# A change to a kernel

A Trainium2 kernel in Tile. Each change is traced through the code before it is run; then its result is given, and at the end why.

## The inputs

From the reference program:

~~~python
D_MODEL = 1024
BATCH = 1
SEQ = 512
DEPTH = 2
GRID_W = 64
EPS = 1e-6
A_HEADS = 8
A_KV_HEADS = 2
A_HEAD_DIM = 64
A_GROUP = A_HEADS // A_KV_HEADS
A_BLOCK = 128
ROPE_THETA = 10000.0
ROPE_FREQS = A_HEAD_DIM // 4
DN_HEADS = 8
DN_DK = 64
DN_DV = 64
DN_CONV_W = 5
DN_CHUNK = 64
D_FF = 2816
FFN_CONV_W = 3
N_BRANCH = 2
A_Q = A_HEADS * A_HEAD_DIM
A_KV = A_KV_HEADS * A_HEAD_DIM
DN_QK = DN_HEADS * DN_DK
DN_V = DN_HEADS * DN_DV
SPLIT_SIZES = (A_Q, A_KV, A_KV, DN_QK, DN_QK, DN_V, 2 * DN_HEADS, 2 * DN_HEADS, DN_V, N_BRANCH * D_MODEL)
N_IN = A_Q + 2 * A_KV + 2 * DN_QK + 2 * DN_V + 4 * DN_HEADS + N_BRANCH * D_MODEL
HEAD_DIM = 64
Q_BLOCK = 128
NSA_HEADS = 8
NSA_KV_GROUPS = 2
NSA_CMP_LEN = 32
NSA_CMP_STRIDE = 16
NSA_CMP_HIDDEN = 128
NSA_SEL_LEN = 64
NSA_SEL_TOPK = 16
NSA_WINDOW = 512
FORCE_SCORE = 1e9
NSA_WIDTH = NSA_HEADS * HEAD_DIM
NSA_KV_WIDTH = NSA_KV_GROUPS * HEAD_DIM
FOX_HEADS = 8
FOX_WIDTH = FOX_HEADS * HEAD_DIM
MEM_LEN = 256
MEM_HEADS = 4
def setup_inputs(seed=0):
    out = dict(first_inputs(seed))
    for name, value in second_inputs(seed + 1).items():
        if name != "x":
            out[name + "_2"] = value
    return out
def setup_inputs(seed=0):
    import zlib
    import numpy as np
    out = dict(_drawn_inputs(seed))
    spreads = {}
    factors = {'q_norm_g': 8.0,
     'k_norm_g': 8.0,
     'norm_g_2': 4.244,
     'mem_norm_g_2': 8.0,
     'nsa_q_norm_2': 8.0,
     'nsa_k_norm_2': 8.0,
     'cmp_pe_k_2': 8.0,
     'cmp_pe_v_2': 5.955,
     'fox_q_norm_2': 8.0,
     'fox_k_norm_2': 8.0,
     'mem_q_norm_2': 8.0,
     'mem_k_norm_2': 8.0}
    for name, (base, spread) in spreads.items():
        noise = np.random.default_rng([zlib.crc32(name.encode()), seed]).standard_normal(out[name].shape)
        drawn = base * np.exp(spread * noise) if base else spread * noise
        out[name] = jnp.asarray(drawn.astype(out[name].dtype))
    for name, factor in factors.items():
        out[name] = (out[name] * factor).astype(out[name].dtype)
    return out
~~~

## The kernel

This version passes the check below. Parts that the changes do not touch are left out, as marked.

~~~python
from collections import deque
import numpy as np
import concourse.bass as bass
from concourse import mybir
F32 = mybir.dt.float32
F32R = mybir.dt.float32r
BF16 = mybir.dt.bfloat16
I32 = mybir.dt.int32
AF = mybir.ActivationFunctionType
ALU = mybir.AluOpType
AX = mybir.AxisListType
PSUM = bass.MemoryType.PSUM
DRAM = bass.MemoryType.DRAM
LAG = [61, 156, 40]
QUEUE = mybir.DependencyInfo(mybir.DependencyClass.NoSync, mybir.DependencyReason.DATA)
# ... lines 16 to 23 left out
def _const_arrays():
# ... lines 25 to 35 left out
    for b in range(4):
        for part in range(2):
            for half in range(2):
                deca[32 * b + 2 * half + part, 64 * half : 64 * half + 64] = 1.0
# ... lines 40 to 51 left out
    for hh in range(4):
        for par in range(2):
            for base in (0, 32):
                selp[base + 2 * hh + par, hh, 64 * par : 64 * par + 64] = 1.0
# ... lines 56 to 75 left out
_CONSTS = _const_arrays()
_COFF, _o = {}, 0
for _k, _v in _CONSTS.items():
    _COFF[_k] = (_o, _v.shape[1])
    _o += _v.shape[1]
def bc(ap, n):
    u = ap.unsqueeze(len(ap.shape))
    return u.to_broadcast(list(ap.shape) + [n])
def bch(ap, n, axis):
    u = ap.unsqueeze(axis)
    s = list(ap.shape)
    s.insert(axis, n)
    return u.to_broadcast(s)
class Net:
    def __init__(self, tc, I, consts, out):
        self.tc, self.nc, self.I, self.out = tc, tc.nc, I, out
        self.consts = consts
        nc = tc.nc
        self.V, self.G, self.S, self.PE = nc.vector, nc.gpsimd, nc.scalar, nc.tensor
        self.n = 0
        self._ctx = []
        self.bg, self.debt, self.after = [], 0.0, None
        self.aid, self.share = (0.0, 0.0), [0.0, 0.0]
        self.last, self.behind, self.begun, self.pin = deque(maxlen=LAG[0]), False, False, 0
    def pool(self, name, **kw):
        cm = self.tc.tile_pool(name=name, **kw)
        p = cm.__enter__()
        return p, cm
    def gpool(self, name, **kw):
        p, cm = self.pool(name, **kw)
        self._ctx.append(cm)
        return p
    def close(self):
        self.pgc.__exit__(None, None, None)
        for cm in reversed(self._ctx):
            cm.__exit__(None, None, None)
    def share_banks(self, on):
        self.flush()
        self.pgc.__exit__(None, None, None)
        self.pg, self.pgc = self.pool("pg", bufs=1 if on else 3, space=PSUM)
        self.ps = ((self.pg, "as"), (self.pg, "at")) if on else ((self.pa, "pa"), (self.pt, "pt"))
    def t(self, pool, shape, tag, dtype=F32, bufs=None):
        self.n += 1
        kw = {} if bufs is None else {"bufs": bufs}
        return pool.tile(list(shape), dtype, name=f"{tag}_{self.n}", tag=tag, **kw)
# ... lines 121 to 138 left out
    def need(self, name):
        while any(n == name for n, _ in self.bg):
            self.step()
    def lead(self, gens, amid=True):
        norm = self.g_end_norm()
        steps = [g for g, n in gens for _ in range(n)]
# ... lines 145 to 147 left out
        for i, g in enumerate(steps):
# ... lines 149 to 151 left out
        for _ in norm:
            pass
        self.after = None
        self.led = [g for g, _ in gens]
# ... lines 156 to 170 left out
                return e.value if also else e.value[0]
    @staticmethod
    def weave(*streams):
        at = [0.0] * len(streams)
        out = [None] * len(streams)
        live = set(range(len(streams)))
        while live:
            k = min(live, key=lambda i: (at[i] / streams[i][1], i))
            try:
                c = next(streams[k][0])
                at[k] += c
                yield c
            except StopIteration as e:
                out[k] = e.value
                live.discard(k)
        return out
# ... lines 187 to 192 stand in the diff
        if not self.behind:
            self.last.append(ins.ins.name)
        elif self.last:
            self.tc.add_manual_dep(ins.ins, self.last[self.pin], QUEUE, reason="behind the foreground")
        return ins
    def tr(self, out, in_):
        k = in_.shape[0]
        return self.pe(self.PE.transpose(out, in_, self.ident[0:k, 0:k]))
    def tt(self, out, a, b, op, eng=None):
        return (eng or self.V).tensor_tensor(out, a, b, op)
    def stt(self, out, a, s, b, op0, op1):
        return self.V.scalar_tensor_tensor(out, a, s, b, op0, op1)
    def act(self, out, in_, f=AF.Copy, **kw):
        return self.S.activation(out, in_, f, **kw)
    def split(self, hi, lo, src, scale=None):
        if scale is None:
            self.act(hi, src)
            self.tt(lo, src, hi.bitcast(F32), ALU.subtract)
        else:
            self.act(hi, src, AF.Copy, scale=scale)
            self.stt(lo, src, scale, hi.bitcast(F32), ALU.mult, ALU.subtract)
    def rsqrt(self, y, v, post=1.0):
# ... lines 215 to 220 left out
        for it in range(3):
            self.tt(a, b, b, ALU.mult)
            self.stt(a, a, -0.5, v, ALU.mult, ALU.mult)
            last = it == 2
            self.stt(y if last and post == 1.0 else b, a, 1.5, b, ALU.add, ALU.mult)
# ... lines 226 to 252 left out
    def setup(self):
        nc, I = self.nc, self.I
# ... lines 255 to 259 left out
        self.pa = self.gpool("pa", bufs=2, space=PSUM)
        self.pt = self.gpool("pt", bufs=2, space=PSUM)
        self.po = self.gpool("po", bufs=1, space=PSUM)
        self.pg, self.pgc = self.pool("pg", bufs=3, space=PSUM)
        self.ps = (self.pa, "pa"), (self.pt, "pt")
# ... lines 265 to 284 left out
        for k, name in enumerate(("norm_mix_g", "norm_ffn_g", "norm_g_2", "mem_norm_g_2")):
# ... lines 286 to 290 left out
        r3 = [self.t(ld, [88, 128], f"r3_{l}_{k}") for l in range(DEPTH) for k in range(2)]
# ... lines 292 to 309 left out
    def col_pieces(self, o, pieces):
        for r, nrow in pieces:
            ps = self.t(self.pt, [128, T], "pt")
            self.tr(ps[:, 0:nrow], r[0:nrow, :])
            self.V.tensor_copy(self.cols[:, o : o + nrow], ps[:, 0:nrow])
            o += nrow
    def row(self, pool, name, l, n, part=0, tag=None):
        a = self.t(pool, [128, n], tag or "r_" + name, bufs=None if tag else 1)
        src = self.I[name][l]
        if len(src.shape) == 2:
            src = src[part] if src.shape[1] == n else src.rearrange("a b -> (a b)")
        self.nc.sync.dma_start(a, src.unsqueeze(0).to_broadcast([128, n]))
        return a
    def wload(self, w, k0, nk, cols):
        nc_ = sum(n for _, n in cols)
        st = self.t(self.wp, [128, 512], "st", bufs=3)
        st, wh, wl = (
            a[:, 0 : nk * nc_].rearrange("p (k n) -> p k n", k=nk)
            for a in (st, self.t(self.wp, [128, 512], "wh", F32R), self.t(self.wp, [128, 512], "wl", F32R))
        )
        o = 0
        for c0, n in cols:
            src = w[k0 * 128 : (k0 + nk) * 128, c0 : c0 + n].rearrange("(k p) n -> p k n", p=128)
            self.nc.sync.dma_start(st[:, :, o : o + n], src)
# ... lines 334 to 337 left out
        eng = None
        if self.share[k] >= 1.0:
            self.share[k] -= 1.0
            eng = self.G
        self.tt(wl, st, wh.bitcast(F32), ALU.subtract, eng)
        return wh, wl
    def g_fm(self, w, K, c0, ncols, xh, xl, evac, width=256, bank=None):
        nk = K // 128
        for cc in range(0, ncols, width):
# ... lines 347 to 349 left out
            ps = [bank(cc // 128 + i) if bank else self.t(self.pg, [128, T], "pg") for i in range(nf)]
# ... lines 351 to 366 left out
    def g_tm(self, w, K, c0, xh, xl, evac, ntok=NT, bank=None):
        nb = ntok // 2
        ps = [self.t(*(bank if b and bank else (self.pg, [128, T], "pg"))) for b in range(nb)]
# ... lines 370 to 385 left out
    def g_tmw(self, w, K, c0, xh, xl, evac, banks):
        ps = [self.t(p, [128, T], n) for p, n in banks]
        nk = K // 128
        for k in range(nk):
            wh, wl = self.wload(w, k, 1, [(c0, 512)])
            for t, o in enumerate(ps):
# ... lines 392 to 397 left out
        for t, o in enumerate(ps):
# ... lines 399 to 401 left out
        pa, pg = (self.pa, "pa"), (self.pg, "pg")
        return (pa, pa, (self.po, "po"), pg) if inner else (pg, pa, pa, pg)
    def g_tm32(self, w, cols, ps):
        wh, wl = self.wload(w, 0, NK, cols)
# ... lines 406 to 414 left out
        for t in range(NT):
            self.tr(ps[:, 32 * t : 32 * t + 32], d[:, 128 * t : 128 * t + 128])
# ... lines 417 to 419 left out
    def put_x(self, k, x, gcol, spill=True):
        if spill:
            self.nc.gpsimd.dma_start(self.xd[:, k, :], x)
        if gcol is None:
# ... lines 424 to 430 left out
        if self.s1 is None:
# ... lines 432 to 435 left out
    def g_end_norm(self):
        ps = self.t(self.pt, [128, T], "pt")
        for t in range(NT):
            last = self.mm(ps[:, t : t + 1], self.s1[:, 128 * t : 128 * t + 128], self.ones)
        yield last
# ... lines 441 to 446 left out
        ps = self.t(self.pt, [128, T], "pt")
        for t in range(NT):
            last = self.mm(ps[:, 128 * t : 128 * t + 128], self.rt[:, t : t + 1].to_broadcast([128, 128]), self.ident)
        yield last
        self.R = self.t(self.xp, [128, T], "R")
        self.normed = self.act(self.R, ps).ins.name
# ... lines 453 to 455 left out
    def load_x(self, kind=0, lead=None):
        ld, xi = self.xin, self.xi
        self.begin_x()
        for k in range(NK):
            ps = self.t(self.pt, [128, T], "pt")
            for t in range(NT):
                last = self.tr(ps[:, 128 * t : 128 * t + 128], xi[:, t, 128 * k : 128 * k + 128])
# ... lines 463 to 465 left out
        self.after = last
        self.late()
        self.after = None
        self.lead(lead() if lead else [], False)
        self.xinc.__exit__(None, None, None)
    def residual(self, pool, w, K, hh, hl, scale, gcol, lead=None):
        old = self.xd
        self.begin_x()
        def evac(i, ps):
# ... lines 475 to 481 left out
            self.put_x(i, xn, gcol, spill=gcol is not None)
            if gcol is None:
                self.store(pool, i, xn)
        self.gemm_fm(w, K, 0, D, hh, hl, evac)
        if gcol is not None:
            self.lead(lead() if lead else [])
    def store(self, pool, k, xn):
        ps = self.t(self.pt, [128, T], "pt")
        for t in range(NT):
            self.tr(ps[:, 128 * t : 128 * t + 128], xn[:, 128 * t : 128 * t + 128])
# ... lines 492 to 511 left out
    def ffn(self, l, gcol, lead=None):
# ... lines 513 to 516 left out
        hh = [self.t(pool, [128, T], f"hh{i}", F32R, bufs=1) for i in range(nf)]
        hl = [self.t(pool, [128, T], f"hl{i}", F32R, bufs=1) for i in range(nf)]
        for f0 in range(0, nf, 2):
# ... lines 520 to 522 left out
            for i in range(2):
# ... lines 524 to 528 left out
                self.split(hh[f0 + i], hl[f0 + i], th)
        self.residual(pool, self.I["w_down"][l], D_FF, hh, hl, 0.5, gcol, lead)
        cm.__exit__(None, None, None)
    def small(self, n, tag, bufs=4):
        return self.t(self.sm, [128, n], tag, bufs=bufs)
    def rope_table(self, pool, tag, cs, g, a, out=None):
# ... lines 535 to 544 left out
    def rope(self, pool, dst, src, tab, b, a):
        c, s = tab
        _, m, nh, _ = src.shape
# ... lines 548 to 563 left out
        for i, a in enumerate(dst):
            hs = slice(nd * i, nd * i + nd)
            self.tt(a, x[:, :, hs], y[:, :, hs], ALU.add, self.G)
    def head_ms(self, pool, ms, src, b, h0, tag="hsq", bufs=None):
        _, m, nh, d = src.shape
        sq = self.t(pool, [128, T], tag, bufs=bufs)[:, 0 : m * nh * d].rearrange("p (t h d) -> p t h d", t=m, h=nh)
        self.act(sq, src, AF.Square)
        for j in range(m):
            self.V.tensor_reduce(ms[:, m * b + j, h0 : h0 + nh], sq[:, j], AX.X, ALU.add)
    def head_r(self, r, ms, d, post, rt=None, rt2=None):
        _, nt, nh = ms.shape
        v = self.small(nt * nh, "hv", 2)
        vv = v.rearrange("p (t h) -> p t h", t=nt)
        self.tt(vv, ms, bc(rt2, nh), ALU.mult)
# ... lines 578 to 580 left out
        self.tt(r, y.rearrange("p (t h) -> p t h", t=nt), bc(rt, nh), ALU.mult)
    def scale_heads(self, x, r):
        for t in range(NT):
            self.tt(x[:, t], x[:, t], bc(r[:, t], x.shape[3]), ALU.mult, self.G)
    def bank(self, g):
        return self.t(self.pa, [128, T], "pa") if g else self.t(self.pt, [128, T], "pt")
    def heads4(self, pool, tag):
        return self.t(pool, [128, NT, 256], tag, F32R).bitcast(F32).rearrange("p t (h d) -> p t h d", h=4)
    def to_fm(self, hi, lo, srcs):
        ps = self.t(self.pt, [128, T], "pt")
        n = 128 * len(srcs)
        for t, s in enumerate(srcs):
            self.tr(ps[:, 128 * t : 128 * t + 128], s)
        self.split(hi, lo, ps[:, 0:n])
    def to_heads(self, a, srcs):
        ps = self.t(self.pt, [128, T], "pt")
        for t, s in enumerate(srcs):
            self.tr(ps[:, 128 * t : 128 * t + 128], s)
        for i in range(2):
            hs, ls = slice(64 * i, 64 * i + 64), slice(64 - 64 * i, 128 - 64 * i)
            self.split(a[i][hs], a[i][ls], ps[hs])
# ... lines 602 to 607 left out
    def g_attn(self, pool, qk, v, hd, nkeys, mult, po, first=True, last=True, causal=False, extra=None, hp=None):
        for t in range(NT):
# ... lines 610 to 614 left out
            qs = slice(128 * t, 128 * t + 128)
            more = causal or extra is not None
            for i, (a, b) in enumerate(qk):
                self.mm(ps[:, 0:n], a[:, qs], b[:, 0:n], i == 0, i == len(qk) - 1 and not more)
            if extra is not None:
                extra(ps[:, 0:n], n, not causal)
            if causal:
                self.mm(ps[:, qs], self.identb, self.negb16["neg"], False, True)
            nb = self.small(1, "anb")
            self.V.tensor_reduce(nb, ps[:, 0:n], AX.X, ALU.max, negate=True)
# ... lines 625 to 629 left out
            m = mult(t) if mult is not None else None
            if m is not None:
# ... lines 632 to 639 left out
            for j in range(n // 128):
                self.tr(pt[:, 128 * j : 128 * j + 128], p[:, 128 * j : 128 * j + 128])
            src = pt[:, 0:n].rearrange("p (j q) -> p j q", q=128)
            half = slice(128 * (t % 2), 128 * (t % 2) + 128)
            self.split(ph[:, 0 : n // 128, half], pl[:, 0 : n // 128, half], src)
            if t % 2 == 1:
                for j in range(n // 128):
                    c = 128 if causal and j == t else 0
                    cs = slice(128 * (t - 1) + c, 128 * (t + 1))
                    s, e = first and t == 1 and j == 0, last and t == NT - 1 and j == n // 128 - 1
                    if len(v[j]) == 1:
                        self.mm(po[:, cs], v[j][0], ph[:, j, c:256], s, False, True)
                        self.mm(po[0:hd, cs], v[j][0][:, 0:hd], pl[:, j, c:256], False, e, True)
                    else:
                        self.mm(po[:, cs], v[j][0], ph[:, j, c:256], s, False, True)
                        self.mm(po[:, cs], v[j][1], ph[:, j, c:256], False, False, True)
                        self.mm(po[:, cs], v[j][0], pl[:, j, c:256], False, e, True)
            yield 3.0
    def v_tiles(self, pool, ng, bufs=None):
        return self.t(pool, [128, NT, ng, 2, 64], "v", F32R, bufs=bufs)
    def split_v(self, v, t, ps):
        src = ps.rearrange("p (h d) -> p h d", d=64)
        self.split(v[:, t, :, 0], v[:, t, :, 1], src, self.rt[:, t : t + 1])
    def head_v(self, v, g):
        return [(v[:, t, g].rearrange("p u d -> p (u d)"),) for t in range(NT)]
    def g_grid_inputs(self, l, qd, kd, vd):
        w = self.I["w_in"][l]
        pool, cm = self.pool(f"gi{l}", bufs=2)
        cs = self.const(pool, "c1"), self.const(pool, "s1")
        tq = self.rope_table(pool, "tq", cs, self.row(pool, "q_norm_g", l, 64), 2)
        tk = self.rope_table(pool, "tk", cs, self.row(pool, "k_norm_g", l, 64), 2)
# ... lines 671 to 681 left out
        def evac_kv(b, ps):
# ... lines 683 to 686 left out
            kr.append(kb)
            for j in range(2):
                self.split_v(v, 2 * b + j, ps[:, j, 128:256])
        bank = self.po, [128, T], "po"
        yield from self.g_tm(w, D, 512, self.xh, self.xl, evac_kv, NT, bank)
# ... lines 692 to 695 left out
        for t in range(NT):
            for u in range(2):
                self.tt(k2[:, t, :, u, :], kr[t // 2][:, t % 2], bc(rk[:, t, :], 64), ALU.mult, self.G)
        for g in range(2):
            out(kd[:, g], [k2[:, t, g].rearrange("p u d -> p (u d)") for t in range(NT)], False)
        for c in range(2):
# ... lines 702 to 707 left out
            yield from self.g_tm(w, D, 256 * c, self.xh, self.xl, evac_q, NT, bank)
            self.head_r(rq, msq, 64, 0.125, self.rt, self.rt2)
            self.scale_heads(qb, rq)
            for i in range(2):
                src = [qb[:, t, 2 * i : 2 * i + 2, :].rearrange("p h d -> p (h d)") for t in range(NT)]
                out(qd[:, 2 * c + i], src, True)
        cm.__exit__(None, None, None)
    def g_grid_attention(self, l, pool, hp, qd, kd, vd, ad):
        for h in range(8):
            g, hs = h // 4, slice(64 * (h % 2), 64 * (h % 2) + 64)
            if h % 4 == 0:
                k = self.t(pool, [128, 2, T], "k", F32R, bufs=1)
                self.nc.gpsimd.dma_start(k, kd[:, g])
# ... lines 721 to 723 left out
            if h % 2 == 0:
                q = self.t(pool, [128, 2, T], "q", F32R)
                self.nc.gpsimd.dma_start(q, qd[:, h // 2])
# ... lines 727 to 731 left out
            self.act(a[hs], po[64:128])
            self.tt(a[hs], a[hs], po[0:64], ALU.add)
            if h % 2 == 1 and h < 7:
                self.nc.sync.dma_start(ad[:, h // 2, :], a)
        o = []
        for n in ("ph", "pl"):
            x = [self.t(hp, [128, 2, T], n, F32R) for _ in range(2)]
            o.append([x[f // 2][:, f % 2] for f in range(4)])
        self.split(o[0][3], o[1][3], a)
        for f in range(3):
            a = self.t(pool, [128, T], "p", bufs=3)
            self.nc.sync.dma_start(a, ad[:, f, :])
            self.split(o[0][f], o[1][f], a)
        return o
    def g_dn_gates(self, l, pool, ep, ip):
# ... lines 747 to 749 left out
        dtb, alog = self.row(ip, "dn_dt_bias", l, 16), self.row(ip, "dn_a_log", l, 16)
        ps = self.t(self.pa, [128, T], "pa")
        yield from self.g_tm32(w, [(2304, 32)], ps)
        ps = ps[:, 0:128].rearrange("p (t c) -> p t c", t=NT)
# ... lines 754 to 767 left out
        ps = self.t(self.pa, [128, T], "pa")
# ... lines 769 to 779 left out
        eg, eg3 = tm("eg", pool)
        self.act(eg, gc, AF.Exp)
        gr = self.t(ip, [128, T], "cva")
        ps = self.t(self.pa, [128, T], "pa")
        for d, u in ((0, "uf"), (1, "ub")):
            for t in range(NT):
                self.mm(ps[64 * d : 64 * d + 8, 128 * t : 128 * t + 128], g3[:, t, 8 * d : 8 * d + 8], U[u])
            r = slice(64 * d, 64 * d + 8)
# ... lines 788 to 794 left out
        for d in range(2):
            for part in range(2):
                src = gr[64 * d + 32 * part : 64 * d + 32 * part + 8]
                self.nc.sync.dma_start(gd[part, d].rearrange("g h n -> (g h) n"), src)
        for gg in range(2):
            for d in range(2):
                b = 32 * (2 * gg + d)
                for k in range(2):
                    src = gd[:, d, gg].rearrange("q h (t a i) -> q (h t) a i", a=2, i=64)[:, :, k]
                    dst = fb[b + 2 * k : b + 2 * k + 2].rearrange("q h (t i) -> q (h t) i", i=64)
                    self.nc.sync.dma_start(dst, src)
                    src = gd[k, d, gg].rearrange("h (t n) -> t h n", n=128)
                    self.nc.sync.dma_start(fa[b + 4 + 4 * k : b + 8 + 4 * k], src)
# ... lines 808 to 811 left out
        ps = self.t(self.pa, [128, T], "pa")
        p4 = ps[:, 0:64].rearrange("p (n d h) -> p n d h", n=8, d=2)
        for c in range(8):
            t, half = c // 2, self.blk2[:, c % 2 : c % 2 + 1].to_broadcast([128, 64])
            for par in range(2):
                for d in range(2):
                    rhs = g3[:, t, 8 * d : 8 * d + 8].rearrange("p (h b) -> p h b", b=2)[:, :, par]
                    self.mm(p4[64 * par : 64 * par + 64, c if d == 0 else 7 - c, d, :], half, rhs)
        self.act(gt, p4, AF.Exp)
        return beta3, fac, kds3, eg3, gt
    def g_dn_inputs(self, l, pool, ip, g):
# ... lines 823 to 825 left out
        for kind in range(3):
            dst = self.t(pool, [128, NT, 256], "tm" + "qkv"[kind], bufs=2)
            out["qkv"[kind]] = dst
            def evac(i, ps, kind=kind, dst=dst):
# ... lines 830 to 842 left out
                for t in range(NT):
                    self.tr(pt[:, 128 * t : 128 * t + 128], a[:, 128 * t : 128 * t + 128])
                p3 = pt.rearrange("p (t n) -> p t n", t=NT)
                self.act(dst[:, :, 128 * i : 128 * i + 128], p3, AF.Copy, scale=0.5 if kind == 2 else 1.0)
                if kind < 2:
                    sq = self.t(ip, [128, T], "cvt")
                    self.act(sq, pt, AF.Square)
                    self.V.tensor_reduce(ms[:, kind, :, 2 * i : 2 * i + 2],
                                         sq.rearrange("p (t h d) -> p t h d", t=NT, h=2), AX.X, ALU.add)
# ... lines 852 to 857 left out
        for kind in range(2):
            a = out["qkv"[kind]].rearrange("p t (h d) -> p (t h) d", d=64)
            self.tt(a, a, bc(r[:, 16 * kind : 16 * kind + 16], 64), ALU.mult)
        return out
    def g_dn_decay(self, l, pool, g, G):
        beta3, (fa, fb), kds3, eg3, gt = G
        E = [self.t(pool, [128, 4, NT, 64], "e4", bufs=4) for d in range(2)]
        for d in range(2):
            rows = slice(32 * (2 * g + d), 32 * (2 * g + d) + 12)
            mask = bch(self.negb16["negf" if d == 0 else "negb"], NT, 1)
            for h in range(0, 4, 2):
# ... lines 869 to 876 left out
                self.tt(e, e, bc(beta3[:, :, ch : ch + 2].rearrange("p t c -> p c t"), 64), ALU.mult, self.G)
                yield 1.2
        return E
    def g_dn_solve(self, l, pool, ep, sp, g, x, E):
        V = self.V
        fm = {}
        for k in "kq":
            f = self.t(sp, [128, 2, T], "fm", bufs=4)
            fm[k] = [f[:, hh] for hh in range(2)]
            for hh in range(2):
                pt = self.bank(g)
                for t in range(NT):
                    self.tr(pt[:, 128 * t : 128 * t + 128], x[k][:, t, 128 * hh : 128 * hh + 128])
                self.act(fm[k][hh], pt)
            yield 1.5
        BB = self.t(sp, [128, 2, 16, 64], "BB")
        bnb = self.t(sp, [128, 16, 64], "bnb")
        qk = self.t(pool, [128, 2, 16, 64], "qk")
# ... lines 895 to 909 stand in the diff
                    if src == "q":
                        self.tt(heads(qk[:, d], par), p3, e, ALU.mult)
                    else:
                        dst = heads(BB[:, 0] if d == 0 else bnb, par)
                        self.stt(dst, p3, -1.0, e, ALU.mult, ALU.mult)
                yield 2.5
        V.transpose(BB[:, 1].rearrange("p m n -> p (m n)"), bnb.rearrange("p m n -> p (m n)"))
        dg = self.t(ep, [128, 32, 32], "e4", bufs=4)
        L = self.t(ep, [128, 32, 32], "e4", bufs=4)
        tmp = self.t(ep, [128, 961], "e4", bufs=4)
        bb = BB.rearrange("p d m n -> p (d m) n")
        for Q in range(4):
            s = slice(32 * Q, 32 * Q + 32)
            o = 32 * (Q % 2)
            self.act(dg[s], bb[s, :, o : o + 32])
        V.transpose(L, dg.rearrange("p c r -> p r c"))
# ... lines 926 to 933 left out
        O1, O2 = (self.t(sp, [128, 32, 32], "fm", bufs=4) for _ in range(2))
# ... lines 935 to 937 left out
        for Q in range(4):
            s = slice(32 * Q, 32 * Q + 32)
# ... lines 940 to 945 left out
        ps = self.bank(g)
# ... lines 947 to 956 left out
        ps = self.bank(g)
# ... lines 958 to 964 left out
        for a in range(2):
            s = slice(64 * a, 64 * a + 32)
            V.tensor_copy(TT[s, 0, :, 32:64], p3[s])
            s = slice(64 * a + 32, 64 * a + 64)
            self.act(TT[s, 1, :, 0:32], p3[s])
        yield R1[7]
        return (TT[:, 0], TT[:, 1]), qk
    def g_dn_scan(self, l, pool, g, x, G, tt_, qk, od):
        beta3, fac, kds3, eg3, gt = G
        V = self.V
        o = od[g]
        half = [slice(0, 64), slice(64, 128)]
        S = None
        for i in range(NT):
            toks = (i, NT - 1 - i)
            kd, kes = [], []
            eng = self.G if i else V
            qps = self.bank(g)
            for d in range(2):
                t = toks[d]
                hs = slice(8 * d + 4 * g, 8 * d + 4 * g + 4)
                k4 = x["k"][:, t, :].rearrange("p (h n) -> p h n", h=4)
                q4 = x["q"][:, t, :].rearrange("p (h n) -> p h n", h=4)
                ke = self.t(pool, [128, 4, 64], f"kq{g}")
                self.tt(ke, k4, bc(eg3[:, t, hs], 64), ALU.mult, eng)
                kes.append(ke)
                b = self.t(pool, [128, 4, 64], f"kd{d}{g}", bufs=1)
                self.tt(b, k4, bc(kds3[:, t, hs], 64), ALU.mult, eng)
                kd.append(b)
                qd = self.t(pool, [128, 4, 64], f"kq{g}")
                self.tt(qd, q4, bc(eg3[:, t, hs], 64), ALU.mult, eng)
                for hh in range(2):
                    c = 256 * d + 128 * hh
                    self.tr(qps[:, c : c + 128], qd[:, 2 * hh : 2 * hh + 2].rearrange("p h n -> p (h n)"))
            qf = self.t(pool, [128, 2, 2, 128], f"qf{g}", bufs=1)
# ... lines 1000 to 1009 stand in the diff
            yield 3.0
            for n in (2 * i, 2 * i + 1):
# ... lines 1012 to 1040 stand in the diff
                        new = X[cs[d] % 2][:, 6:8]
                        if S is None:
                            V.tensor_copy(Sn[:, d], new)
                        else:
                            sg = self.t(pool, [128, 2, 64], f"Sg{d}{g}", bufs=1)
# ... lines 1046 to 1062 stand in the diff
                    dst = o[:, :, 64 * cs[d] : 64 * cs[d] + 64]
                    if n < 4:
                        self.act(dst, X[a][:, 4:6])
                    else:
                        self.tt(dst, dst, X[a][:, 4:6], ALU.add)
                    if n > 0:
                        for par in range(2):
                            dp = dst[half[par]]
                            self.tt(dp, dp, X[par][half[par], 2 * d : 2 * d + 2], ALU.add)
                if n < 7:
                    S = Sn
    def g_dn_out(self, l, pool, zd, od, out):
        z = [self.t(pool, [128, T], "z", bufs=4) for _ in range(4)]
        rr = self.t(pool, [128, T], "rr", F32R, bufs=1)
        self.G.memset(rr.bitcast(F32), 0.0)
        ms = self.small(32, "oms", 2)
        m3 = ms.rearrange("p (t h) -> p t h", t=NT)
        for f in range(4):
# ... lines 1081 to 1083 left out
            ps = self.bank(f % 2)
            for t in range(NT):
                last = self.mm(ps[:, 2 * t : 2 * t + 2], sq[:, 128 * t : 128 * t + 128], self.blk2)
            self.V.tensor_copy(m3[:, :, 2 * f : 2 * f + 2], ps[:, 0:8].rearrange("p (t h) -> p t h", t=NT))
        yield last
# ... lines 1089 to 1091 left out
        ps = self.bank(0)
        for t in range(NT):
            last = self.tr(ps[0:8, 128 * t : 128 * t + 128], r[:, 8 * t : 8 * t + 8])
        self.act(rr[0:8], ps[0:8])
        self.tt(rr[32:40], ps[0:8], rr[0:8].bitcast(F32), ALU.subtract)
        yield last
        banks = [self.bank(f % 2) for f in range(4)]
        for f in range(4):
            last = self.mm(banks[f], self.selp[:, f], rr)
        yield last
# ... lines 1102 to 1119 left out
    def delta_net(self, l, od, inputs, attention):
# ... lines 1121 to 1123 left out
        def prepare():
            G = yield from self.g_dn_gates(l, pool, ep, ip)
# ... lines 1126 to 1132 left out
        (G, x, E), _ = self.run(prepare(), R1[4], (inputs, R1[6]))
# ... lines 1134 to 1149 left out
        _, _, oa = self.run(
# ... lines 1151 to 1164 left out
    def mixer(self, l):
        self.last = deque(self.last, maxlen=LAG[0])
        I = self.I
# ... lines 1168 to 1170 left out
        ad = self.t(self.dr, [128, 4, T], f"ad{l}")
        qd = self.t(self.dr, [128, 4, 2, T], f"qd{l}")
        kd = self.t(self.dr, [128, 2, 2, T], f"kd{l}")
# ... lines 1174 to 1184 left out
        inputs = self.g_grid_inputs(l, qd, kd, vd)
        oa, hcm = self.delta_net(l, od, inputs, lambda pool, hp: self.g_grid_attention(l, pool, hp, qd, kd, vd, ad))
# ... lines 1187 to 1202 left out
        for n in (4, 8, 4):
            for _ in range(n):
# ... lines 1205 to 1208 left out
        self.after = None
# ... lines 1210 to 1226 left out
    def g_mem_inputs(self, l, pool):
        I, V = self.I, self.V
        ip, cm = self.pool(f"mi{l}", bufs=2)
        g = self.col(3, l)
        ms = self.small(2, "mms", 2)
        m2 = self.small(4, "mms2", 2).rearrange("p (t k) -> p t k", t=2)
        mt = []
        for t in range(2):
            a = self.t(ip, [128, D], "mt")
            self.nc.sync.dma_start(a, I["mem_2"][0, 128 * t : 128 * t + 128, :])
            mt.append(a)
            for k in range(2):
                j = self.t(ip, [128, T], "hsq")
                i = self.act(j, a[:, T * k : T * k + T], AF.Square, accum_out=m2[:, t, k : k + 1])
                self.tc.add_manual_dep(i.ins, self.normed, QUEUE, reason="behind the norm")
# ... lines 1242 to 1249 left out
        for k in range(NK):
            ps = self.t(self.pt, [128, T], "pt")
            for t in range(2):
                self.tr(ps[:, 128 * t : 128 * t + 128], mt[t][:, 128 * k : 128 * k + 128])
            self.split(mh[k], ml[k], ps[:, 0:256], g(k))
        w = I["w_mem_kv_2"][l]
        ks = self.small(8, "mks", 2).rearrange("p (t h) -> p t h", t=2)
        kr = []
        def evac_k(t, ps):
            k = ps.rearrange("p (t h d) -> p t h d", t=1, d=128)
            self.head_ms(ip, ks, k, t, 0)
            a = self.t(ip, [128, D], "mt")[:, 0:T].rearrange("p (h d) -> p h d", h=4)
            self.act(a, k[:, 0])
            kr.append(a)
# ... lines 1264 to 1266 left out
        self.head_r(rk, ks, 128, 1.0, rm, rm2)
        K = []
        for t in range(2):
            self.tt(kr[t], kr[t], bc(rk[:, t], 128), ALU.mult)
        for i in range(4):
            kh, kl = self.t(pool, [128, T], "kh", F32R, bufs=4), self.t(pool, [128, T], "kl", F32R, bufs=4)
            self.to_fm(kh[:, 0:256], kl[:, 0:256], [kr[t][:, i] for t in range(2)])
            K.append((kh, kl))
        vv = []
        for c in range(2):
            v = self.t(pool, [128, 2, 2, 256], "v", F32R)
            vv.append((v[:, 0], v[:, 1]))
        def evac_v(t, ps):
            for c in range(2):
                self.split(vv[c][0][:, t], vv[c][1][:, t], ps[:, 256 * c : 256 * c + 256], rm[:, t : t + 1])
        yield from self.g_tmw(w, D, 512, mh, ml, evac_v, pas)
        cm.__exit__(None, None, None)
        return K, vv
    def g_mem_query(self, l, pool):
        I = self.I
        ip, cm = self.pool(f"mq{l}", bufs=2)
        g = self.t(ip, [128, 128], "g", bufs=1)
        self.tt(g, self.row(ip, "mem_q_norm_2", l, 128), self.row(ip, "mem_k_norm_2", l, 128), ALU.mult)
        Q = []
# ... lines 1291 to 1299 left out
        for i in range(4):
            qh, ql = self.t(pool, [128, T], "qh", F32R, bufs=4), self.t(pool, [128, T], "ql", F32R, bufs=4)
            self.to_fm(qh, ql, [qb[:, t, i] for t in range(NT)])
            Q.append((qh, ql))
        cm.__exit__(None, None, None)
        return Q
    def g_nsa_compress(self, l, pool, cs):
        I, V = self.I, self.V
        w = I["w_in_2"][l]
        ip, cm = self.pool(f"nc{l}", bufs=2)
        cs = tuple(a.rearrange("p (t d) -> p t d", t=NT) for a in cs)
        src = [self.t(ip, [128, NT, 128], f"src{i}", bufs=1) for i in range(2)]
        def evac(b, ps):
            k = ps[:, :, 0:128].rearrange("p t (h d) -> p t h d", d=64)
            kb = self.t(ip, [128, 2, 2, 64], "kb")
            self.rope(ip, kb, k, cs, b, 1)
            for j in range(2):
                t = 2 * b + j
                r = self.rt[:, t : t + 1]
                V.tensor_scalar(src[0][:, t], kb[:, j].rearrange("p h d -> p (h d)"), r, None, ALU.mult)
                self.act(src[1][:, t], ps[:, j, 128:256], AF.Copy, scale=r)
        yield from self.g_tm(w, D, 512, self.xh, self.xl, evac)
        out = []
        for i, kind in enumerate("kv"):
# ... lines 1324 to 1335 left out
            self.tr(ps[:, 0:16], pe)
# ... lines 1337 to 1339 left out
            for t in range(NT):
                self.tr(ps[:, 128 * t : 128 * t + 128], src[i][:, t])
            X = self.t(ip, [128, 2, 8, 66], "X", bufs=1)
            V.memset(X[:, 1, :, 64:66], 0.0)
            tok = ps.rearrange("p (n m b) -> p b m n", m=8, b=2)
            for g in range(2):
                for b in range(2):
                    for k in range(2):
                        rows = slice(64 * b, 64 * b + 64)
                        self.tt(X[rows, k, :, 32 * g : 32 * g + 32], tok[64 * g : 64 * g + 64, b],
                                bc(pet[rows, 8 * k : 8 * k + 8], 32), ALU.add)
            ps = self.t(self.pt, [128, T], "pt")[0:64, 0:128]
            for m in range(16):
                k = m // 8
                self.mm(ps, X[:, k, m % 8, k : k + 64], w1[m], m == 0, m == 15)
            th = self.t(ip, [64, 128], "cth")
            self.act(th, ps, AF.Tanh, scale=0.5)
            hs = self.t(ip, [64, 128], "chs")
            self.stt(hs, th, 1.0, ps, ALU.add, ALU.mult)
            ps = self.t(self.pt, [128, T], "pt")
            self.tr(ps[:, 0:64], hs)
            if kind == "k":
# ... lines 1362 to 1371 left out
                g0 = self.row(ip, "nsa_k_norm_2", l, 64, 0)
                kd = self.t(ip, [64, 2, 64], "ckd")
                for u in range(2):
                    self.stt(kd[:, u], ps, r, g0[0:64], ALU.mult, ALU.mult)
                ps = self.t(self.pt, [128, T], "pt")
                self.tr(ps[:, 0:64], kd.rearrange("p u d -> p (u d)"))
                hi, lo = (self.t(pool, [128, 64], n, F32R, bufs=1) for n in ("kch", "kcl"))
                self.split(hi, lo, ps[:, 0:64])
                out.append((hi, lo))
            else:
# ... lines 1382 to 1389 left out
                for hh in range(4):
                    r, g = slice(32 * hh, 32 * hh + 32), hh // 2
                    self.split(vc[r, hh, 0], vc[r, hh, 1], ps[r, 64 * g : 64 * g + 64])
                out.append(vc)
# ... lines 1394 to 1396 left out
    def g_nsa_inputs(self, l, pool, fg):
        I, V = self.I, self.V
        w = I["w_in_2"][l]
        rp, rcm = self.pool(f"nr{l}", bufs=1)
        cs = self.const(rp, "c2"), self.const(rp, "s2")
        tq = self.rope_table(rp, "tq", cs, self.row(rp, "nsa_q_norm_2", l, 64), 1)
# ... lines 1403 to 1408 left out
        Q = []
# ... lines 1410 to 1423 left out
        K, vv, kr = [], [self.v_tiles(pool, 2) for _ in range(2)], []
# ... lines 1425 to 1438 left out
        for br in range(2):
            rk = rks[:, :, 2 * br : 2 * br + 2]
            kd = self.heads4(pool, "pl").rearrange("p t (h u) d -> p t h u d", u=2)
# ... lines 1442 to 1450 left out
        ps = self.t(self.pa, [128, T], "pa")
# ... lines 1452 to 1460 left out
    def nsa_cmp(self, l, pool, Q, kc, gt, par):
# ... lines 1462 to 1467 left out
        ps = self.t(self.pa, [128, T], "pa")
        p4 = ps.rearrange("p (t h n) -> p t h n", t=NT, h=4)
        for t in range(NT):
            for hh in range(4):
                c = slice(32 * (hh // 2), 32 * (hh // 2) + 32)
                (a, ka), (b, kb) = self.pairs(Q[hh][par], kc[0][:, c], kc[1][:, c])
                qs = slice(128 * t, 128 * t + 128)
# ... lines 1475 to 1497 left out
    def g_nsa_attention(self, l, pool, N, zd, o):
        Q, K, vv, kc, vc, gt = N
        for h in (0, 2, 4, 6, 1, 3, 5, 7):
            if h < 2:
                ph, pl = self.nsa_cmp(l, pool, Q, kc, gt, h)
            g, hs = h // 4, slice(64 * (h % 2), 64 * (h % 2) + 64)
# ... lines 1504 to 1513 left out
    def g_fox_inputs(self, l, pool, kp, fg):
        I, V = self.I, self.V
# ... lines 1516 to 1524 left out
        ps = self.t(self.pt, [128, T], "pt")
# ... lines 1526 to 1535 left out
        Q, K = [], []
        for kind in range(2):
# ... lines 1538 to 1554 left out
            for c in range(2):
# ... lines 1556 to 1558 left out
                for i in range(2):
# ... lines 1560 to 1564 left out
                    kd = self.heads4(pool, "pl").rearrange("p t (h u) d -> p t h u d", u=2)
# ... lines 1566 to 1573 left out
        vv = [self.v_tiles(pool, 4) for _ in range(2)]
# ... lines 1575 to 1580 left out
    def g_fox_attention(self, l, pool, Fx, zd, o):
        Q, K, vv, cr = Fx
        for h in range(8):
            hs = slice(64 * (h % 2), 64 * (h % 2) + 64)
# ... lines 1585 to 1593 left out
    def g_mem_attention(self, l, pool, Q, KV, zd, o):
        K, vv = KV
# ... lines 1596 to 1607 left out
    def block2(self, l, gcol, lead=None):
        self.last = deque(self.last, maxlen=LAG[1])
        I = self.I
# ... lines 1611 to 1619 left out
        def gates(i, f0=0, f1=8):
            tiles = self.tanh_tiles(w, 4896 + 1024 * i, 8, lambda f: thd[:, 8 * i + f, :])
# ... lines 1622 to 1643 left out
        KV = self.run(self.g_mem_inputs(l, pool), RATIO[0])
        Q = self.run(self.g_mem_query(l, pool), RATIO[1])
# ... lines 1646 to 1651 left out
        N = self.run(self.g_nsa_inputs(l, pool, fg), RATIO[3])
# ... lines 1653 to 1664 left out
        self.last = deque(self.last, maxlen=LAG[2])
# ... lines 1666 to 1669 left out
        for _ in range(2 * NK + 2):
# ... lines 1671 to 1687 left out
def build(tc, I, consts, out, plan=None, g0=0):
# ... lines 1689 to 1730 left out
~~~

## The check

Each version is built for the chip and then run in the instruction-level simulator with its race detector on. The run must end, and the outputs must be finite and agree with the reference within bounds. A version can fail by a data race, a semaphore race, a deadlock, NaN or inf, wrong values, a read of memory that it has not written, or a refusal by the build. The simulator fills memory that was never written with NaN and refuses most reads of bytes that still belong to an earlier tile. Tile gives a tile its slot at its first write; tiles of one tag take their slots in the order in which the code first writes them, while other ready work may be reordered; a deadlock over slots is found when the kernel is built.

## Change 1, to the kernel above

~~~diff
--- before.py
+++ after.py
@@ -187,6 +187,13 @@
     def mm(self, out, lhsT, rhs, start=True, stop=True, skip=False):
         kw = {"skip_group_check": True} if skip else {}
         return self.pe(self.PE.matmul(out, lhsT, rhs, start=start, stop=stop, **kw))
+    def turns(self, mms):
+        last = None
+        for out, lhsT, rhs in mms:
+            i = self.mm(out, lhsT, rhs)
+            if last is not None:
+                self.tc.add_manual_dep(i.ins, last.ins.name, QUEUE, reason="row tiles in turns")
+            last = i
     def pe(self, ins):
         if self.after is not None:
             self.tc.add_manual_dep(ins.ins, self.after.ins.name, QUEUE, reason="behind the norm")
@@ -895,15 +902,19 @@
         def heads(x, par):
             return x.rearrange("p (hh b t) n -> p hh b (t n)", hh=2, b=2)[:, :, par]
         for src in "kq":
+            pss = [self.bank(g) for _ in range(2)]
+            mms = []
+            for hh in range(2):
+                for c in range(8):
+                    for par in range(2):
+                        ks = slice(64 * par, 64 * par + 64)
+                        cs = slice(64 * c, 64 * c + 64)
+                        o = 256 * hh + 64 * (c // 2)
+                        out = pss[par][64 * (c % 2) : 64 * (c % 2) + 64, o : o + 64]
+                        mms.append((out, fm["k"][hh][ks, cs], fm[src][hh][ks, cs]))
+            self.turns(mms)
             for par in range(2):
-                ps = self.bank(g)
-                ks = slice(64 * par, 64 * par + 64)
-                for hh in range(2):
-                    for c in range(8):
-                        t, a = c // 2, c % 2
-                        cs = slice(64 * c, 64 * c + 64)
-                        o = 256 * hh + 64 * t
-                        self.mm(ps[64 * a : 64 * a + 64, o : o + 64], fm["k"][hh][ks, cs], fm[src][hh][ks, cs])
+                ps = pss[par]
                 p3 = ps.rearrange("p (m n) -> p m n", m=2)
                 for d in range(2):
                     e = heads(E[d].rearrange("p h t n -> p (h t) n"), par)
@@ -1000,10 +1011,9 @@
             self.act(qf.rearrange("p d h n -> p (d h n)"), qps)
             wps = [self.bank(g) for _ in range(2)]
             for d in range(2):
-                for a in range(2):
-                    for h in (0, 1, 2, 3):
-                        oc = 128 * d + 64 * (h // 2)
-                        self.mm(wps[a][half[h % 2], oc : oc + 64], kes[d][half[a], h], tt_[d][half[a], 4 * h + toks[d]])
+                self.turns((wps[a][half[h % 2], 128 * d + 64 * (h // 2) : 128 * d + 64 * (h // 2) + 64],
+                            kes[d][half[a], h], tt_[d][half[a], 4 * h + toks[d]])
+                           for h in range(4) for a in range(2))
             wt = self.t(pool, [128, 2, 2, 2, 64], f"wt{g}", bufs=1)
             for a in range(2):
                 self.act(wt[:, a].rearrange("p d h n -> p (d h n)"), wps[a][:, 0:256])
@@ -1012,29 +1022,22 @@
                 cs = (n, 7 - n)
                 X = [self.bank(g).rearrange("p (s n) -> p s n", n=64) for _ in range(2)]
                 y = self.t(pool, [128, 4, 64], f"y{g}")
-                for h in range(4):
-                    for d in range(2):
-                        a = cs[d] % 2
-                        vv = x["v"][half[a], toks[d], 64 * h : 64 * h + 64]
-                        self.mm(X[a][half[a], h], tt_[d][half[a], 4 * h + toks[d]], vv)
+                ad = [(cs[d] % 2, d) for d in range(2)]
+                self.turns((X[a][half[a], h], tt_[d][half[a], 4 * h + toks[d]],
+                            x["v"][half[a], toks[d], 64 * h : 64 * h + 64]) for h in range(4) for a, d in ad)
                 for a in range(2):
                     self.act(y[half[a]], X[a][half[a], 0:4])
                 yield 1.0
                 if n > 0:
-                    for par in range(2):
-                        for hh in range(2):
-                            for d in range(2):
-                                a = cs[d] % 2
-                                self.mm(X[par][half[a], 4 + hh], wt[half[par], a, d, hh], S[half[par], d, hh])
+                    self.turns((X[par][half[a], 4 + hh], wt[half[par], a, d, hh], S[half[par], d, hh])
+                               for hh in range(2) for a, d in ad for par in range(2))
                     yield 1.5
                     for par in range(2):
                         yv = y.rearrange("p (hh b) n -> p hh b n", b=2)[:, :, par]
                         self.tt(yv, yv, X[par][:, 4:6], ALU.subtract)
                 if n < 7:
-                    for d in range(2):
-                        a = cs[d] % 2
-                        for h in range(4):
-                            self.mm(X[a][half[h % 2], 6 + h // 2], kd[d][half[a], h], y[half[a], h])
+                    self.turns((X[a][half[h % 2], 6 + h // 2], kd[d][half[a], h], y[half[a], h])
+                               for h in range(4) for a, d in ad)
                     yield 1.5
                     Sn = self.t(pool, [128, 2, 2, 64], f"S{g}")
                     for d in range(2):
@@ -1046,17 +1049,12 @@
                             self.tt(sg, S[:, d], bc(gt[:, n, d, 2 * g : 2 * g + 2], 64), ALU.mult, self.G)
                             self.tt(Sn[:, d], sg, new, ALU.add)
                 if n > 0:
-                    for par in range(2):
-                        for d in range(2):
-                            a = cs[d] % 2
-                            for hh in range(2):
-                                qs = qf[half[par], d, hh, 64 * a : 64 * a + 64]
-                                self.mm(X[par][half[par], 2 * d + hh], S[half[par], d, hh], qs)
+                    self.turns((X[par][half[par], 2 * d + hh], S[half[par], d, hh],
+                                qf[half[par], d, hh, 64 * a : 64 * a + 64])
+                               for a, d in ad for hh in range(2) for par in range(2))
                     yield 1.0
-                for d in range(2):
-                    a, t = cs[d] % 2, toks[d]
-                    for h in range(4):
-                        self.mm(X[a][half[h % 2], 4 + h // 2], y[half[a], h], qk[half[a], d, 4 * h + t])
+                self.turns((X[a][half[h % 2], 4 + h // 2], y[half[a], h], qk[half[a], d, 4 * h + toks[d]])
+                           for h in range(4) for a, d in ad)
                 yield 1.0
                 for d in range(2):
                     a = cs[d] % 2
~~~

### Trace

1. The hunks in order.
- Hunk 1 adds `turns`: it issues each `(out, lhsT, rhs)` through `self.mm` with default `start=True, stop=True` and chains each matmul behind the previous one with a `QUEUE` (NoSync) edge on TensorE.
- Hunk 2 (`g_dn_solve`): both PSUM tiles `pss[0]`, `pss[1]` (tag "pa" or "pt", bufs=2) are created up front; the 32 matmuls of one `src` go out with `par` innermost; the readers take `ps = pss[par]`.
- Hunk 3 (`g_dn_scan`, `wps`): the loop order changes from a, h to h, a, in one chain per `d`.
- Hunk 4 (`X`, first three groups): adds `ad`; the orders become (h, d), (hh, d, par), (h, d).
- Hunk 5 (`X`, last two groups): the orders become (d, hh, par) and (h, d).

2. `turns` itself. It is a plain method, and each generator expression handed to it is consumed inside the call, so `d`, `S`, `X`, `ad`, `toks` hold their current values. `mm` returns `self.pe(...)`, which ends in `return ins`; `i.ins` and `last.ins.name` have the forms `pe` already uses in `add_manual_dep(ins.ins, self.after.ins.name, QUEUE, ...)`. Every new edge points from a later-traced matmul to an earlier-traced one. So does the "behind the foreground" edge to `self.last[self.pin]`. Edges that all follow trace order form no cycle among themselves. The number of `pe` calls is unchanged, so the deque of length `LAG[0]` fills at the same rate.

3. Hunk 2, values. Old: `t, a = c // 2, c % 2`, `o = 256*hh + 64*t`, rows `64*a`. New: `o = 256*hh + 64*(c // 2)`, rows `64*(c % 2)`. First trip hh=0, c=0: par 0 writes `pss[0][0:64, 0:64]` from operand partitions 0:64, par 1 writes `pss[1][0:64, 0:64]` from partitions 64:128. Middle trip hh=0, c=5: rows 64:128, columns 128:192. Last trip hh=1, c=7: rows 64:128, columns 448:512. Sixteen blocks of 64×64 cover each bank once. In the old code the read loop's `ks`, `cs`, `o` were not used by the printed readers, which take `p3`, `e`, `qk`, `BB`, `bnb`. The tuples match.

4. Hunk 2, slots. Does holding two banks at once deadlock? `bank(g)` draws from `pa` for g=1 and `pt` for g=0, each with bufs=2, so `pss` needs both slots. The tiles before them are the `pt = self.bank(g)` of the `fm` loop, released by `self.act(fm[k][hh], pt)`, which depends on no `pss` matmul. For `src="q"`, the first matmul needs a slot freed by the readers of the "k" tile `pss[0]`, the second one freed by the readers of `pss[1]`; those `stt` calls need only the 32 "k" matmuls, `E` and `BB`/`bnb`, all traced earlier.
The new feature is that `pss[1]` stays unread across the `yield 2.5` after par=0. Another stream may create a tile of the same tag there. It takes the slot of `pss[0]`, whose readers are already traced. A second such tile would need the slot of `pss[1]`, whose readers are traced later but depend only on matmuls already issued, so they can be scheduled ahead and free it. Which pools the woven streams use is in left-out lines. `share_banks(True)` points `self.ps` at `pg` tags "as" and "at", and the printed scan already holds two `bank(g)` tiles, `X`, over several yields, which indicates that the tag belongs to one stream g in this phase. No cycle appears in the printed lines.

5. Row tiles and banks. The Trainium skill, "PSUM — Partial Sum Buffer", states that two TensorE writes from different row tiles into one bank × quadrant collide, whereas column tiles may share a bank. The row tile is the operands' start partition. For each group:
- hunk 2: operands `[ks]` at 64·par, bank `pss[par]`;
- `wps`: operands `half[a]`, bank `wps[a]`;
- y group: `tt_[d][half[a]]`, `x["v"][half[a]]`, bank `X[a]`;
- `wt`·`S`: operands `half[par]`, bank `X[par]`;
- `kd`·`y`: `half[a]`, `X[a]`;
- `S`·`qf`: `half[par]`, `X[par]`;
- `y`·`qk`: `half[a]`, `X[a]`.
Bank 0 only ever receives row tile 0 and bank 1 only row tile 64, and two live tiles never share a bank. Alternating between them overlaps different row tiles in different banks, which is allowed. Across tile generations a slot may change row tile, but a new tile's first write waits for the release by the old tile's ACT or DVE readers.

6. Accumulation bits. Every matmul has start and stop set, so each overwrites its block and none accumulates. The same skill page states that `first_mm` clears bits and leaves data in place, so neighbouring blocks keep their values in any order. No group stays open between two matmuls, and interleaving cannot split one.

7. Hunk 3. For d=0, h=0: a=0 writes `wps[0][0:64, 0:64]`, a=1 writes `wps[1][0:64, 0:64]`. For d=1, h=3: rows 64:128, columns 128+64=192:256. The read `wps[a][:, 0:256]` is fully covered by 2·4 blocks per bank. The first write still goes to `wps[0]`, then `wps[1]`. With `qps` live in one slot, `wps[1]` needs `self.act(qf..., qps)`, which depends on the transposes traced before. Now the chain stalls at its second matmul rather than its fifth; nothing that `act` needs sits behind it.

8. Hunks 4 and 5, `ad`. n=0: cs=(0,7), ad=[(0,0),(1,1)]. n=3: cs=(3,4), ad=[(1,0),(0,1)]. n=7: cs=(7,0), ad=[(1,0),(0,1)]. The two `a` always differ. On odd n the first write goes to `X[1]` although `X[0]` was created first; the old loop `for h: for d:` had that same sequence, and slots follow the order of writes, so this group is the old order plus edges.
- `wt`·`S` writes `X[par][half[a], 4+hh]` for all par, a, hh, covering the read `X[par][:, 4:6]`.
- `kd`·`y` writes slots 6:8 of `X[a]` over both halves, covering `X[cs[d] % 2][:, 6:8]`.
- `S`·`qf` writes `X[par][half[par], 0:4]`, after `act(y...)` read those slots; Tile tracks that WAR and serializes same-bank pairs of engines.
- `y`·`qk` uses `4*h + toks[d]`, equal to the old `t`. The printed lines after it use `a`, `cs`, `dst`, not `t`; `t` stays bound from the earlier loop in any case. `a` is reassigned at `a = cs[d] % 2` before use.
`S` is first read at n=1, set by `S = Sn` at n=0, and `S = Sn` follows all uses in a trip.

9. Space. No new SBUF tile and no new tag; PSUM stays at pa 2, pt 2, po 1, pg 3 banks.

10. Weighing. The set of matmuls, their operands and their outputs are unchanged, each bank keeps a single row tile, and the new edges follow trace order. The riskiest new access is `pss[1]`, held across `yield 2.5` while both slots of the tag are taken; it is closed by its readers depending only on the matmuls of `self.turns(mms)`, traced before the yield. A slot deadlock through unprinted streams remains the residual risk. The version is expected to pass.

Verdict before the run: it passes the check (chance of passing: 84 in 100).

### Result

The version deadlocked.

~~~text
DeadlockException: Deadlock detected!
Tile kd00_759_4038 (needed by I-4039, InstTensorTensor from kernel.py::209) is waiting for a slot of tag 'kd00' of pool 'dnc0' (bufs=1); all of that tag's slots are held by kd00_596_3381.
Tile kd10_762_4046 (needed by I-4047, InstTensorTensor from kernel.py::209) is waiting for a slot of tag 'kd10' of pool 'dnc0' (bufs=1); all of that tag's slots are held by kd10_599_3389.
Tile kd01_770_4084 (needed by I-4085, InstTensorTensor from kernel.py::209) is waiting for a slot of tag 'kd01' of pool 'dnc0' (bufs=1); all of that tag's slots are held by kd01_607_3427.
Tile kd11_773_4092 (needed by I-4093, InstTensorTensor from kernel.py::209) is waiting for a slot of tag 'kd11' of pool 'dnc0' (bufs=1); all of that tag's slots are held by kd11_610_3435.
Tile pt_603_3398 (needed by I-3400, InstMatmult from kernel.py::189) is waiting for a slot of tag 'pt' of pool 'pt' (bufs=2); all of that tag's slots are held by pt_594_3378, pt_602_3397.
Tile pa_614_3444 (needed by I-3446, InstMatmult from kernel.py::189) is waiting for a slot of tag 'pa' of pool 'pa' (bufs=2); all of that tag's slots are held by pa_605_3424, pa_613_3443.
Tile kq0_600_3391 (needed by I-3392, InstTensorTensor from kernel.py::209) is waiting for a slot of tag 'kq0' of pool 'dnc0' (bufs=2); all of that tag's slots are held by kq0_595_3379, kq0_598_3387.
Tile kq1_611_3437 (needed by I-3438, InstTensorTensor from kernel.py::209) is waiting for a slot of tag 'kq1' of pool 'dnc0' (bufs=2); all of that tag's slots are held by kq1_606_3425, kq1_609_3433.
Tile wh_1107_5660 (needed by I-5663, InstActivation from kernel.py::213) is waiting for a slot of tag 'wh' of pool 'wts' (bufs=4); all of that tag's slots are held by wh_1079_5526, wh_1084_5548, wh_1093_5592, wh_1102_5638.
Tile st_1122_5726 (needed by I-5729, InstDMACopy from kernel.py::340) is waiting for a slot of tag 'st' of pool 'wts' (bufs=3); all of that tag's slots are held by st_1106_5659, st_1111_5681, st_1116_5703.
[cut]
~~~

## Trying a fix

The message is cut, but its first part shows a ring in `g_dn_scan`, i=0. For g=0, `qps` is pt_594, `kes` are kq0_595 and kq0_598, the second `qd` is kq0_600, and `wps` are pt_602 and pt_603. kq0_600 waits for kq0_595, whose last d=0 readers write pt_603. That waits for pt_594, whose `act` needs kq0_600's transposes, or for pt_602. The old a-before-h order left all a=0 matmuls free, so `act` could empty pt_602. Hunk 3's `turns` puts the second matmul, I-3400, before them; step 7 missed this. g=1 repeats it with kq1_611 and pa_614. A repair must finish `qps` before `kes` take both `kq` slots. Reordering needs no extra buffer and keeps the turns; a third `kq` slot costs space.

~~~diff
--- before.py
+++ after.py
@@ -995,12 +995,5 @@
                 t = toks[d]
                 hs = slice(8 * d + 4 * g, 8 * d + 4 * g + 4)
-                k4 = x["k"][:, t, :].rearrange("p (h n) -> p h n", h=4)
                 q4 = x["q"][:, t, :].rearrange("p (h n) -> p h n", h=4)
-                ke = self.t(pool, [128, 4, 64], f"kq{g}")
-                self.tt(ke, k4, bc(eg3[:, t, hs], 64), ALU.mult, eng)
-                kes.append(ke)
-                b = self.t(pool, [128, 4, 64], f"kd{d}{g}", bufs=1)
-                self.tt(b, k4, bc(kds3[:, t, hs], 64), ALU.mult, eng)
-                kd.append(b)
                 qd = self.t(pool, [128, 4, 64], f"kq{g}")
                 self.tt(qd, q4, bc(eg3[:, t, hs], 64), ALU.mult, eng)
@@ -1010,4 +1003,14 @@
             qf = self.t(pool, [128, 2, 2, 128], f"qf{g}", bufs=1)
             self.act(qf.rearrange("p d h n -> p (d h n)"), qps)
+            for d in range(2):
+                t = toks[d]
+                hs = slice(8 * d + 4 * g, 8 * d + 4 * g + 4)
+                k4 = x["k"][:, t, :].rearrange("p (h n) -> p h n", h=4)
+                ke = self.t(pool, [128, 4, 64], f"kq{g}")
+                self.tt(ke, k4, bc(eg3[:, t, hs], 64), ALU.mult, eng)
+                kes.append(ke)
+                b = self.t(pool, [128, 4, 64], f"kd{d}{g}", bufs=1)
+                self.tt(b, k4, bc(kds3[:, t, hs], 64), ALU.mult, eng)
+                kd.append(b)
             wps = [self.bank(g) for _ in range(2)]
             for d in range(2):
~~~

Both `qd` tiles now need only their transposes to be released, so `qps` empties into `qf` before `wps` needs two banks. The two `ke` tiles then fill the two `kq` slots until the `wps` turns read them. Values, the order of TensorE calls and space totals stay the same. In the later groups, `X`, `y`, `S` and `kd` wait only for earlier-traced readers. A second ring through left-out streams is the remaining risk, and a small one. Chance of passing: 88 in 100.

The patched version passed the check.

The pass confirms that writing both `qd` tiles before the `ke` tiles breaks the ring; nothing was run on a chip. The patch cures the fault for the check and keeps every chain of `turns`. In return, the first `ke` can be written only once a `qd` has been transposed. One correction: "puts the second matmul, I-3400, before them" does not hold for the first of the a=0 matmuls, which stands before it. "A repair must finish `qps`" first is too strong as well: hunk 3's old order of `wps`, or the third `kq` slot that the text names, opens the ring too.

## Why change 1 failed

The check's rule decides: a tile gets its slot at its first write, and the slot comes back only after the last access to the tile that holds it. Before the change, no edge put a `wps[0]` matmul behind a `wps[1]` one, so ready work could be reordered past the wait for a slot. That freedom alone protected these lines, for in the order of the code the slots already did not suffice.

On a chip. The build stops while the instructions are being ordered, so no program exists and nothing reaches a chip.

The trace in hindsight. Step 7 went wrong: "nothing that `act` needs sits behind it." It assumed that transposes traced earlier can run earlier and never asked for the slot of their input. The printed loop creates four tiles of tag `f"kq{g}"` per trip, and the two `ke` in `kes` stay live until the `wps` matmuls. The `bufs=1` overrides beside it suggest only that the pool's default is not 1; the pool line is left out, and the count of two comes from the message, but the trace should have asked for it.

"Stalls at its second matmul rather than its fifth" is right about the new chain but wrong as a comparison: the old code had no chain to stall.

Step 2 covered only the manual edges; slot waits can point forward in trace order. Step 10 placed the risk on `pss[1]` and unprinted streams; the cycle needs neither, and the message's `wh` and `st` lines are weight tiles of `wload` without which it closes.

To carry over. When ordering edges put work behind the first write of a tile that may have to wait for a slot, follow the release of each tile that holds a slot of that tag back through the slots of its inputs. An input traced earlier can wait on an instruction traced later when it shares a tag with that instruction's operand.
